# A change to a kernel

A Trainium2 kernel in Tile. Each change is traced through the code before it is run; then its result is given, and at the end why.

## The inputs

From the reference program:

~~~python
D_MODEL = 1024
BATCH = 1
SEQ = 1024
DEPTH = 2
N_MIXERS = 2
HEAD_DIM = 64
N_Q_HEADS = D_MODEL // HEAD_DIM
N_KV_HEADS = N_Q_HEADS // 4
GROUP = N_Q_HEADS // N_KV_HEADS
Q_DIM = N_Q_HEADS * HEAD_DIM
KV_DIM = N_KV_HEADS * HEAD_DIM
QKV_DIM = Q_DIM + 2 * KV_DIM
WINDOW = 128
BLOCK = 128
ROT_DIM = HEAD_DIM // 4
ROPE_THETA = 500000.0
NEG_INF = -1e30
HGRN_DK = 128
HGRN_HEADS = D_MODEL // HGRN_DK
HGRN_DV = D_MODEL // HGRN_HEADS
CHUNK = 64
D_FF = 4 * D_MODEL
NORM_EPS = 1e-5
N_ATTN_LAYERS = (DEPTH + N_MIXERS - 1) // N_MIXERS
N_HGRN_LAYERS = DEPTH // N_MIXERS
kernel_name = "hybrid_swa_sink_hgrn2_sqrelu"
_drawn_inputs = setup_inputs
def setup_inputs(seed: int = 0) -> dict:
    key = jax.random.key(seed)
    ks = jax.random.split(key, 16)
    f32 = jnp.float32
    def nrm(k, shape, scale):
        return jax.random.normal(k, shape, f32) * scale
    x = jax.random.normal(ks[0], (BATCH, SEQ, D_MODEL), f32)
    positions = jnp.broadcast_to(jnp.arange(SEQ, dtype=jnp.int32)[None, :], (BATCH, SEQ))
    return {
        "x": x,
        "positions": positions,
        "mix_norm": 1.0 + nrm(ks[1], (DEPTH, D_MODEL), 0.02),
        "mlp_norm": 1.0 + nrm(ks[2], (DEPTH, D_MODEL), 0.02),
        "final_norm": 1.0 + nrm(ks[3], (D_MODEL,), 0.02),
        "attn_w_qkv": nrm(ks[4], (N_ATTN_LAYERS, D_MODEL, QKV_DIM), D_MODEL ** -0.5),
        "attn_b_qkv": nrm(ks[5], (N_ATTN_LAYERS, QKV_DIM), 0.02),
        "attn_sinks": nrm(ks[6], (N_ATTN_LAYERS, N_Q_HEADS), 0.5),
        "attn_w_o": nrm(ks[7], (N_ATTN_LAYERS, Q_DIM, D_MODEL), Q_DIM ** -0.5),
        "hgrn_w_in": nrm(ks[8], (N_HGRN_LAYERS, D_MODEL, 4 * D_MODEL), D_MODEL ** -0.5),
        "hgrn_g_norm": 1.0 + nrm(ks[9], (N_HGRN_LAYERS, HGRN_HEADS * HGRN_DV), 0.02),
        "hgrn_w_o": nrm(ks[10], (N_HGRN_LAYERS, HGRN_HEADS * HGRN_DV, D_MODEL), D_MODEL ** -0.5),
        "hgrn_lower_bounds": nrm(ks[11], (DEPTH, HGRN_HEADS * HGRN_DK), 0.1),
        "mlp_w_up": nrm(ks[12], (DEPTH, D_MODEL, D_FF), D_MODEL ** -0.5),
        "mlp_w_down": nrm(ks[13], (DEPTH, D_FF, D_MODEL), D_FF ** -0.5),
    }
def setup_inputs(seed=0):
    import zlib
    import numpy as np
    out = dict(_drawn_inputs(seed))
    spreads = {}
    factors = {'mix_norm': 4.24,
     'final_norm': 8.943,
     'attn_sinks': 37.87,
     'hgrn_g_norm': 22.663,
     'hgrn_lower_bounds': 8.0,
     'mlp_norm': 5.717}
    for name, (base, spread) in spreads.items():
        noise = np.random.default_rng([zlib.crc32(name.encode()), seed]).standard_normal(out[name].shape)
        drawn = base * np.exp(spread * noise) if base else spread * noise
        out[name] = __import__('jax').numpy.asarray(drawn.astype(out[name].dtype))
    for name, factor in factors.items():
        out[name] = (out[name] * factor).astype(out[name].dtype)
    return out
~~~

## The kernel

This version passes the check below. Parts that the changes do not touch are left out, as marked.

~~~python
import heapq
from contextlib import ExitStack
import numpy as np
import concourse.bass as bass
import concourse.tile as tile
from concourse import mybir
from concourse.masks import make_identity
F32 = mybir.dt.float32
F32R = mybir.dt.float32r
I32 = mybir.dt.int32
AF = mybir.ActivationFunctionType
ALU = mybir.AluOpType
AX = mybir.AxisListType
P = 128
T = 1024
D = 1024
KT = D // P
NH = 2
TH = T // NH
# ... lines 20 to 22 left out
N_PAR = 6 * KT
NHQ = 16
NG = 4
HD = 64
# ... lines 27 to 34 left out
BUFS = {"a": 60, "t": 18, "m": 6, "sm": 8, "wr": 6, "wh": 5, "wl": 5, "p": 4, "q": 4}
# ... lines 36 to 42 left out
    def __init__(self, buf, steps=(), part=None):
        self.buf, self.steps, self.part = buf, steps, part
# ... lines 45 to 50 left out
    def bitcast(self, dt):
        return self._then("bitcast", (dt,), {})
# ... lines 53 to 69 left out
        self.freed, self.previous, self.read = 0.0, None, {}
# ... lines 71 to 94 left out
class Op:
    __slots__ = ("ways", "tail", "bufs", "first", "before", "after", "banks", "table", "rank", "form", "index",
                 "wait", "ready", "engine", "begin", "end", "late", "then")
# ... lines 98 to 111 left out
TABLES = {AF.Sqrt: "sqrt", AF.Sin: "sin", AF.Exp: "exp", AF.Tanh: "exp"}
# ... lines 113 to 121 left out
HK = KT // 2
# ... lines 123 to 125 left out
class Schedule:
# ... lines 127 to 130 left out
    def add(self, ways, outs, ins, tail=0.0, form=None, table=None):
        op = Op()
        op.ways, op.tail, op.form, op.table, op.index = ways, tail, form, table, len(self.ops)
        lead = self.lead
        if any(isinstance(v, View) and v.buf.tag == "p" for v in ins):
            lead = max(lead, EVACUATE)
        op.late = None
        at = len(self.ops) if self.group is None else self.group
        op.rank, op.after, op.first = (at - lead, len(self.ops)), [], []
        before, bufs = set(), {}
        for views, writes in ((ins, False), (outs, True)):
            for v in views:
                if isinstance(v, View):
                    bufs[v.buf] = None
                    before.update(v.buf.conflicts(v.part, writes))
        for views, writes in ((ins, False), (outs, True)):
            for v in views:
                if isinstance(v, View):
                    v.buf.note(op, v.part, writes)
        before.discard(op)
        op.bufs, op.before = list(bufs), list(before)
        op.banks = [v.buf for v in ins if isinstance(v, View) and v.buf.tag in "pq"]
        for b in op.bufs:
            if b.uses == 0:
                op.first.append(b)
                self.tags.setdefault((id(b.pool), b.tag), []).append(b)
            b.uses += 1
            b.users.append(op)
        for o in before:
            o.after.append(op)
        self.ops.append(op)
# ... lines 162 to 267 left out
    def backward(self, done):
        end = max(op.end for op in done)
        place, heaps, free_at = {}, {e: [] for e in ENGINES}, dict.fromkeys(ENGINES, end)
        for k, op in enumerate(done):
            place[op], op.then, op.wait, op.late = k, [], 0, end
# ... lines 273 to 289 left out
        def push(op):
            heapq.heappush(heaps[op.engine], (-op.late, -place[op], op))
# ... lines 292 to 294 left out
        while any(heaps.values()):
            e = max((e for e in ENGINES if heaps[e]), key=lambda e: min(free_at[e], heaps[e][0][2].late - heaps[e][0][2].tail))
            _, _, op = heapq.heappop(heaps[e])
            op.late = min(free_at[e], op.late - op.tail) - op.ways[e][1]
            if e == "PE":
                op.late = min(op.late, op.begin)
            free_at[e] = op.late
            for o, gap in behind[op]:
                o.late = min(o.late, op.late - gap)
# ... lines 304 to 306 left out
        for op in done:
            if op.engine != "PE":
                op.rank = (op.late, op.index)
# ... lines 310 to 329 left out
class Net:
    def __init__(self, ctx, tc, io):
        self.nc, self.io = tc.nc, io
        self.s = Schedule()
        self.n = 0
        self.x = None
        self.pool = ctx.enter_context(tc.tile_pool(name="sb", bufs=1))
        self.pp = ctx.enter_context(tc.tile_pool(name="ps", bufs=1, space=bass.MemoryType.PSUM))
# ... lines 338 to 343 stand in the diff
        self.memset(self.mean, 1.0 / D)
        self.eps = self.const((P, 1))
        self.memset(self.eps, EPS)
        zero = self.t(F32, (P, P))
        self.memset(zero, 0.0)
        self.warm(zero)
        self.ident = self.const((P, P))
        self.square = [self.const((P, BPH)) for _ in range(NH)]
        self.op("Pool", nc.gpsimd.affine_select, [self.ident], [zero], 300,
                self.ident, zero, [[-1, P]], ALU.not_equal, 1.0, base=0, channel_multiplier=1)
    def warm(self, zero, n=WARM, tag="p", cost=430.0):
        ps = self.psum(tag)
# ... lines 356 to 360 left out
    def const(self, shape, dt=F32):
        return self.tile(f"c{self.n}", 1, shape, dt)
    def a(self, dt=F32, shape=(P, TH)):
        return self.tile("a", BUFS["a"], shape, dt)
    def t(self, dt=F32, shape=(P, TH), tag="t"):
        return self.tile(tag, BUFS[tag], shape, dt)
    def psum(self, tag="p"):
        return self.tile(tag, BUFS[tag], (P, TH), F32, self.pp)
    def op(self, engine, fn, outs, ins, cost, *args, tail=0.0, form=None, table=None, **kw):
        self.s.add({engine: self.call(fn, *args, **kw) + (cost,)}, outs, ins, tail, form, table)
# ... lines 371 to 374 left out
    def keep(self, v):
        d = self.tile(f"d{self.n}", 1, (P, TH), F32, self.dram)
        self.dma(d, v, 4 * P * TH)
        return d
    def dma(self, out, in_, nbytes, least=450.0, late=0.0):
        tail = LOAD if isinstance(out, View) and out.buf.tag[0] != "d" else STORE
        self.op("SP", self.nc.sync.dma_start, [out], [in_], max(least, nbytes / 320.0), out, in_, tail=tail + late)
    def dma_add(self, out, y):
        self.op("Pool", self.nc.gpsimd.dma_start, [out], [out, y], 900.0, out, y, accum_op=ALU.add, tail=SUM)
    def dma_sum(self, out, x, *more):
        self.dma(out, x, 4 * P * TH)
        for y in more:
            self.dma_add(out, y)
    def memset(self, out, value, e="DVE", late=()):
        self.op(e, self.engine(e).memset, [out], list(late), 300, out, value)
    def engine(self, e):
        return self.nc.gpsimd if e == "Pool" else self.nc.vector
    def act(self, out, in_, func, n=TH, bias=None, scale=1.0, accum=None, more=0.0):
        kw, cost = {}, (52 if in_.buf.tag in "pq" else 94) + n * 0.834 + more
        if bias is not None:
            kw["bias"] = bias
            cost += 95
        if not isinstance(scale, float):
            cost += 95
        if accum is not None:
            kw["accum_out"] = accum
            cost += 95
        self.op("ACT", self.nc.scalar.activation, [out] + [accum] * (accum is not None), [in_, bias, scale], cost,
                out, in_, func, scale=scale, table=TABLES.get(func), **kw)
    def copy(self, out, in_, n=TH, engines=("ACT",), psum=True, more=0.0):
        ways = {"ACT": self.call(self.nc.scalar.copy, out, in_) + ((52 if psum else 94) + n * 0.834 + more,)}
        ways["DVE"] = self.call(self.nc.vector.tensor_copy, out, in_) + (70 + n * (1.04 if psum else 0.52),)
        self.s.add({e: ways[e] for e in engines}, [out], [in_])
    def tt(self, e, out, x, y, alu, n=TH, more=0.0):
        cost = {"DVE": 70 + n * 1.04 + more, "Pool": 147 + n * 2.105}
        engines = ("DVE",) if e == "any" else (e,)
        ways = {e: self.call(self.engine(e).tensor_tensor, out, x, y, alu) + (cost[e],) for e in engines}
        self.s.add(ways, [out], [x, y])
    def stt(self, out, x, scalar, y, op0, op1, n=TH, more=0.0):
        self.op("DVE", self.nc.vector.scalar_tensor_tensor, [out], [x, scalar, y], 70 + n * 1.04 + more + 60 * isinstance(scalar, View),
                out, x, scalar, y, op0, op1)
    def ts(self, e, out, x, s1, s2, op0, op1=None, n=TH, psum=False):
        cost = 68 + n * (1.04 if psum else 0.52) if e == "DVE" else 176 + n * 3.33
        cost += 60 * (isinstance(s1, View) and e == "DVE")
        rest = () if op1 is None else (op1,)
        self.op(e, self.engine(e).tensor_scalar, [out], [x, s1, s2], cost, out, x, s1, s2, op0, *rest)
    def mm(self, out, lhsT, rhs, start, stop, n=TH, rate=1.0, form="whole", late=(), **kw):
        cost = FULL.get(n, n / 2.25 + 4) if rate == 1.0 else n * rate / 2.4 + 4
        self.op("PE", self.nc.tensor.matmul, [out], [lhsT, rhs, *late], cost, out, lhsT, rhs, start=start, stop=stop, form=form, **kw)
# ... lines 424 to 428 left out
    def transpose(self, out, in_):
        self.op("PE", self.nc.tensor.transpose, [out], [in_, self.ident], 109, out, in_, self.ident, form="whole")
    def gain(self, which, kt):
        return self.par[:, which * KT + kt : which * KT + kt + 1]
    def raw(self, src):
        r = self.tile("wr", BUFS["wr"], (P, TH), F32)
        self.dma(r, src, 4 * P * TH)
        return r
    def weight_split(self, z, first=0, engines=("ACT",), parts=False):
        hi, lo = (self.tile(tag, BUFS[tag], (P, TH), F32R) for tag in ("wh", "wl"))
        c, n = slice(first, TH), TH - first
        if parts:
            for i, part in enumerate(PAIR):
                self.copy(hi[:, part].only(i), z[:, part], TH // 2, engines[i : i + 1], False)
        else:
            self.copy(hi[:, c], z[:, c], n, engines, False)
        self.tt("any", lo[:, c], z[:, c], hi[:, c].bitcast(F32), ALU.subtract, n)
        return hi, lo
# ... lines 447 to 451 left out
    def blocks(self, w):
        return [(hi[:, c : c + P], lo[:, c : c + P]) for hi, lo in w for c in range(0, TH, P)]
    def split(self, src, new=None, sign=1.0):
        hi, lo = ((new or self.a)(F32R) for _ in range(2))
        if sign > 0:
            self.copy(hi, src, TH, psum=False)
            self.tt("any", lo, src, hi.bitcast(F32), ALU.subtract)
        else:
            self.act(hi, src, AF.Copy, scale=sign)
            self.stt(lo, src, sign, hi.bitcast(F32), ALU.mult, ALU.subtract)
        return hi, lo
    def load_x(self, halves=range(NH)):
        self.x = self.x or [[None] * NH for _ in range(KT)]
        for hf in halves:
            for kt in range(KT):
                self.x[kt][hf] = self.a()
                self.dma(self.x[kt][hf], self.io["x"][hf, kt], 4 * P * TH)
# ... lines 469 to 477 left out
    def token_rstd(self, acc, inner=1.0, outer=1.0, n=TH, keep=False, more=(), busy=(0, 0)):
        ps = self.psum("q")
        nb = n // P
        parts = [acc, *more]
        for i, z in enumerate(parts):
            self.s.group = len(self.s.ops)
            for j in range(nb):
                first, last = (j == 0, j == nb - 1) if more else (True, True)
                for b in range(0, P, QB):
                    self.mm(ps[b : b + QB, j : j + 1], z[:, j * P + b : j * P + b + QB], self.mean, i == 0 and first,
                            i == len(parts) - 1 and last, QB, 1.28, "columns", skip_group_check=bool(more))
            self.s.group = None
            if busy[i > 0]:
                self.warm(self.ident, busy[i > 0], "q", 217.0)
        v, y, z = (self.t(F32, (P, BPH), "sm")[:, :nb] for _ in range(3))
        self.ts("DVE", v, ps[:, :nb], inner, EPS, ALU.mult, ALU.add, 4)
        self.act(y, v, AF.Sqrt, 4)
        self.op("DVE", self.nc.vector.reciprocal, [y], [y], 100, y, y)
        self.tt("DVE", z, y, y, ALU.mult, 4)
        self.stt(z, v, -0.5 * outer, z, ALU.mult, ALU.mult, 4)
        if keep:
            y, r = self.const((P, BPH)), y
        else:
            r = y
# ... lines 502 to 508 stand in the diff
                self.pool.tile([P, TH], F32, tag=f"{tag}_{k}", name=f"{tag}_first{k}", bufs=1)
    def spread(self, y, n=TH, r=None):
        r = (r or self.psum("q"))[:, :n]
        for j in range(n // P):
            self.mm(r[:, j * P : j * P + P], y[:, j : j + 1].to_broadcast([P, P]), self.ident, True, True, P, 4)
        return r
    def rstd(self, acc, inner=1.0, outer=1.0, n=TH):
        return self.spread(self.token_rstd(acc, inner, outer, n), n)
    def scaled(self, which, hf):
        h = []
        for kt in range(KT):
            x, gain = self.x[kt][hf], self.gain(which, kt)
            hi, lo = self.a(F32R), self.a(F32R)
            if which == hf == kt == 0:
                for i, c in enumerate(PAIR):
                    self.act(hi[:, c].only(i), x[:, c].only(i), AF.Copy, TH // 2, scale=gain)
            else:
                self.act(hi, x, AF.Copy, scale=gain)
            self.stt(lo, x, gain, hi.bitcast(F32), ALU.mult, ALU.subtract)
            h.append((hi, lo))
        total = self.sum_squares([self.x[kt][hf] for kt in range(KT)])
# ... lines 530 to 533 left out
    def square_relu(self, m, hf, c, psum):
        r = c
        if psum:
            r = self.t()
            self.act(r, c, AF.Relu)
            self.stt(r, c, 0.0, r, ALU.max, ALU.mult)
        else:
            on_dve = self.call(self.nc.vector.scalar_tensor_tensor, c, c, 0.0, c, ALU.max, ALU.mult)[0]
            steps = [self.call(self.nc.scalar.activation, c, c, func)[0] for func in (AF.Relu, AF.Square)]
            def on_act():
                for step in steps:
# ... lines 545 to 553 stand in the diff
        self.tt("DVE", self.square[hf], y, y, ALU.mult, 4)
        self.spill(hf)
# ... lines 556 to 601 stand in the diff
        yield from self.begin(2 + layer)
        if not layer:
            self.weigh(0)
    def mlp_second(self):
        self.first = [self.pair_first(m) for m in range(FIRSTS[self.layer])]
        x = self.finish(2 + self.layer, keep=True)
        if not self.layer:
# ... lines 609 to 615 left out
    def strassen_weights(self, first, second, done=(), inner=()):
# ... lines 617 to 620 left out
        self.tt("any", s2, s1, a[0, 0], ALU.subtract)
        self.tt("any", s3, a[0, 0], a[1, 0], ALU.subtract)
        self.tt("any", s4, a[0, 1], s2, ALU.subtract)
        order = [(1, a[0, 0]), (5, s1), (2, a[0, 1]), (6, s2), (3, s4), (7, s3), (4, a[1, 1])]
        order = [(name, z) for name, z in order if name not in done]
        own = {2: a[0, 1], 3: s4, 5: s1}
        for leaf, rows, names, places in inner:
            if rows:
                up, low = (z if isinstance(z, View) else own[z] if isinstance(z, int) else self.raw(z) for z in rows)
# ... lines 630 to 632 left out
                self.tt("any", upper[:, R], upper[:, L], up[:, L], ALU.subtract, 2 * P)
                self.tt("any", lower[:, L], up[:, L], low[:, L], ALU.subtract, 2 * P)
                self.tt("any", lower[:, R], up[:, R], upper[:, R], ALU.subtract, 2 * P)
                self.rows[leaf] = {"12": up, "56": upper, "73": lower, "4": low}
            for name, place in zip(names, places):
                order.insert(place, ((leaf, name), self.rows[leaf][name]))
        self.fourth, self.fifth = s4, s1
# ... lines 640 to 646 stand in the diff
            self.dma(z, kept[j], 4 * P * TH)
            u.append(z)
        L, R = slice(0, 2 * P), slice(2 * P, TH)
        part = lambda x, c, k: tuple(z[:, c].only(k) for z in x)
        x, t = {1: [part(own[j], L, "L") for j in range(2)]}, [self.t() for _ in range(2)]
# ... lines 652 to 658 stand in the diff
                f(z[:, c], j)
        each(t[0], lambda z, j: self.tt("any", z, u[j][:, R], u[j][:, L], ALU.subtract, 2 * P))
        if not homes:
            for name, parts in list(x.items()):
                x[name] = [self.tile(f"d{self.n}", 1, (P, TH), F32, self.dram) for _ in range(2)]
                for d, halves in zip(x[name], zip(*parts)):
                    for c, z in zip((L, R), halves):
                        self.dma(d[:, c].only(c.start), z.bitcast(F32), 4 * P * 2 * P)
            split(5, t[0])
        else:
# ... lines 669 to 676 stand in the diff
        each(t[0], lambda z, j: self.tt("any", z, u[j + 2][:, L], z, ALU.subtract, 2 * P))
        split(4, t[0])
        each(t[1], lambda z, j: self.tt("any", z, u[j + 2][:, R], u[j][:, R], ALU.subtract, 2 * P))
        split(7, t[1])
        return x
    def inner_products(self, leaf, w, x, sums, steps, fresh=()):
        main, side = (self.psum()[:, : 2 * P] for _ in range(2))
# ... lines 684 to 687 left out
        for step in steps:
            for name in step:
                ps, tile, first, start, (i, c) = of[name]
                y = x[name]
                if len(y) == 2 and isinstance(y[0], View):
                    got = [self.t(F32R) for _ in y]
                    for z, k in zip(got, y):
                        self.dma(z.bitcast(F32), k, 4 * P * TH)
# ... lines 696 to 708 left out
    def pair_first(self, m):
# ... lines 710 to 713 left out
        main, own, u1 = self.psum("q"), self.psum(), self.t()
        self.product(main, w[0], self.b[1], True)
        self.copy(u1, main)
        self.product(own, w[1], self.b[2], True)
        self.tt("DVE", u1, own, u1, ALU.add)
        self.square_relu(m, 0, u1, False)
        return main
    def pair(self, m, x, leaves):
# ... lines 722 to 748 left out
        main = self.first[m] if begun else self.psum("q")
        side = self.psum() if m < FIRSTS[self.layer] - 2 else self.psum("q")
# ... lines 751 to 763 left out
        elif not begun:
            own = self.psum()
            self.product(main, w[1], x[1], True)
            u1 = read(main)
            self.product(own, w[2], x[2], True)
            self.tt("DVE", u1, own, u1, ALU.add)
# ... lines 770 to 794 left out
        if leaves and last:
            u3 = self.t()
            z4 = self.inner_products(4, w, self.quarters[4], [self.sums[4][-1][1], u3], ((1, 2), (6,), (5, 7), (3, 4)))
            next(z4)
        self.product(main, w[7], x[7], False)
        if leaves and last:
            next(z4)
            self.copy(u3, main)
        else:
            u3 = read(main)
# ... lines 805 to 807 left out
        if odd or not leaves:
            upper_right(p5, m + half, u3)
        else:
            self.sums[5].append((m + half, u3))
# ... lines 812 to 823 left out
        self.sums[4].append((m + half, u3))
# ... lines 825 to 829 left out
            for n, u in self.sums[3][-2:]:
                self.square_relu(n, 1, u, False)
            for n, u in self.sums[4][-2:]:
                self.square_relu(n, 0, u, False)
    def mlp(self, cut):
        x = self.mlp_second()
        for m in range(MT // 2):
# ... lines 837 to 843 stand in the diff
            self.pair(m, x, m >= INNER[self.layer])
            if self.layer and m == 1:
                self.weigh(0)
                self.weigh(1)
        yield from self.down(cut)
    def hidden(self, i, hf, p):
        z = self.t()
        self.dma(z, self.hid[p + i * MT // 2, hf], 4 * P * TH)
        return z
    def operands(self, name, p, T, S, held=False):
        a = lambda i, k: self.raw(self.io["down"][self.layer, k, p, :, i])
        h = lambda i, hf: self.hidden(i, hf, p)
        def sum_of(tile, x, y, alu=ALU.subtract):
            self.tt("any", tile, x, y, alu)
# ... lines 858 to 880 left out
        got = self.split(w) if held else self.weight_split(w), self.split(x)
# ... lines 882 to 884 left out
    def down(self, cut):
        n, ahead = MT // 2, 2
        T, S, y = {}, {}, {}
        main = [self.psum("q") for _ in range(HK)]
        side = [self.psum() for m in range(HK)]
# ... lines 890 to 900 left out
        def run_pass(names, held=0, kept=()):
            ws, todo = {}, list(range(n))
            for p in range(n):
                while todo and todo[0] <= p + ahead or (todo and todo[0] >= n - held and p >= n - held - 1):
                    q = todo.pop(0)
                    for name in names:
                        ws[name, q] = self.operands(name, q, T, S, q >= n - held or (name, q) in kept)
                if p < n - held:
                    products([name for name in names if (name, p) not in kept], [p], ws, True, n - held - 1)
            return ws
        def scaled_sum(hf, out, z, tokens=slice(0, TH)):
# ... lines 912 to 916 left out
        def residual(m, hf):
            z = self.a()
            self.dma(z, self.x[m][hf], 4 * P * TH)
            return z
        ws = run_pass((1, 5), kept=[(5, n - 1)])
# ... lines 922 to 933 left out
        for hf in range(NH):
            self.copy(self.r[hf], self.spread(self.square[hf], r=side[hf]))
# ... lines 936 to 974 left out
        for tokens in PAIR:
            for m in range(HK):
                products((3,), range(n - held, n), ws, False, n - 1, tokens, [m])
                scaled_sum(1, self.x[m][1], side[m][:, tokens], tokens)
            yield 1, tokens
    def rope_tables(self):
        n = T // NCH
        pos = self.const((P, n), I32)
        self.dma(pos, self.io["pos"], 4 * P * n)
        late = self.x[KT // 2][0]
        posf, ang = self.const((P, n)), self.const((P, n))
        row, pair, freq = self.const((P, 1), I32), self.const((P, 2)), self.const((P, 2))
        self.op("Pool", self.nc.gpsimd.iota, [row], [late], 300, row, pattern=[[0, 1]], base=0, channel_multiplier=1)
        for i, f in enumerate(INV_FREQ):
            k = i // 2 * QB
            self.memset(freq[k : k + QB, i % 2 : i % 2 + 1].only(i), f, "Pool", [late])
        self.ts("DVE", row, row, NCH.bit_length() - 1, 1, ALU.logical_shift_right, ALU.bitwise_and, 1)
        self.op("DVE", self.nc.vector.tensor_copy, [pair[:, 1:]], [row], 100, pair[:, 1:], row)
        self.ts("DVE", pair[:, :1], pair[:, 1:], -1.0, 1.0, ALU.mult, ALU.add, 1)
        self.tt("DVE", freq, freq, pair, ALU.mult, 2)
        self.tt("DVE", freq[:, :1], freq[:, :1], freq[:, 1:], ALU.add, 1)
        freq = freq[:, :1]
        self.op("DVE", self.nc.vector.tensor_copy, [posf], [pos], 100, posf, pos)
        self.ts("DVE", ang, posf, freq, None, ALU.mult, None, n)
        self.trig = []
        for shift in (0.25, 0.0):
            turns, r = self.const((P, n)), self.const((P, n))
            self.ts("DVE", turns, ang, float(0.5 / np.pi), shift, ALU.mult, ALU.add, n)
            self.ts("DVE", turns, turns, MAGIC, MAGIC, ALU.add, ALU.subtract, n)
            self.stt(r, turns, -TWO_PI[0], ang, ALU.mult, ALU.add, n)
            self.stt(r, turns, -TWO_PI[1], r, ALU.mult, ALU.add, n)
            self.stt(r, turns, -TWO_PI[2], r, ALU.mult, ALU.add, n)
            if shift:
                self.ts("DVE", r, r, float(np.pi / 2), None, ALU.add, None, n)
            self.ts("DVE", r, r, PI_DOWN, -PI_DOWN, ALU.min, ALU.max, n)
            self.act(r, r, AF.Sin, n)
            self.trig.append(r)
        minus = self.const((P, n))
        self.ts("DVE", minus, self.trig[1], -1.0, None, ALU.mult, None, n)
        kept = []
        for z in (self.trig[0], self.trig[1], minus):
            d = self.tile(f"d{self.n}", 1, (P, n), F32, self.dram)
            self.dma(d, z, 4 * P * n)
            kept.append(d)
        self.trig = kept
    def table(self, hf, keys):
# ... lines 1021 to 1027 left out
        for z, k, d in ((cos, 0, 0), (cos, half, 0), (sin, 0, 2), (sin, half, 1)):
            src = self.trig[d].rearrange("(i c) t -> i (c t)", i=h)[:, hf * TH : hf * TH + TH]
            self.dma(z[k : k + n].only(k), src.unsqueeze(1).to_broadcast([h, n // h, TH]), 4 * n * TH, 600.0, 5300.0)
        return cos, sin
    def attention_constants(self):
        self.sink = self.const((P, NHQ))
        self.dma(self.sink, self.io["sinks"].partition_broadcast(P), 4 * P * NHQ)
        W = NG * HD
        self.bias_v, self.bias = self.const((P, W)), self.const((P, 10))
        self.dma(self.bias_v, self.io["bv"].partition_broadcast(P), 4 * P * W)
        self.dma(self.bias, self.io["bqk"], 4 * P * 10)
        self.ts("DVE", self.bias[:, 2:], self.bias[:, 2:], HD**-0.5, None, ALU.mult, None, 8)
        diff = self.t(I32, (P, P))
        self.op("Pool", self.nc.gpsimd.iota, [diff], [], 300, diff, pattern=[[1, P]], base=0, channel_multiplier=-1)
        self.prev_mask = self.const((P, P), I32)
        self.ts("DVE", self.prev_mask, diff, 0, None, ALU.is_gt, None, P)
        self.own_t = self.const((P, P))
        self.ts("DVE", self.own_t, diff, 0, None, ALU.is_ge, None, P)
        self.neg = self.const((P, 1))
        self.memset(self.neg, NEG)
# ... lines 1048 to 1050 left out
    def channels(self, ps, r, bias, tables=None):
        z, hi, lo = self.t(), self.t(F32R), self.t(F32R)
        self.tt("DVE", z, ps, r, ALU.mult)
        if tables is None:
            self.act(hi, z, AF.Identity, bias=bias)
            self.stt(lo, z, bias, hi.bitcast(F32), ALU.add, ALU.subtract)
            return hi, lo
# ... lines 1058 to 1066 left out
        self.copy(hi, y, TH, psum=False)
        self.tt("DVE", lo, y, hi.bitcast(F32), ALU.subtract)
        return hi, lo
    def keys(self, hf, ps, r, tables):
# ... lines 1071 to 1075 left out
        read = lambda s: [f"{hf}{s}{d}" for d in (0, ROT, ROT // 2, 3 * ROT // 2, 2 * ROT)]
        rows = self.dk.rearrange("(g s d) t -> g s d t", g=NG, s=2)
        for i, (first, end) in enumerate(K_SPANS):
# ... lines 1079 to 1083 left out
            for g in range(NG):
                src = [rows[g, s][:, a * P : b * P].only(*read(s)) for s in range(2)]
                for k in range(0, P, HD):
                    self.dma(ks[g][k : k + HD, c].bitcast(F32).only(*((m, k) for m in range(a, b))), src[0], 4 * HD * n, 600.0, 800.0)
                self.dma(kl[g][:HD, c].bitcast(F32).only(*range(a, b)), src[1], 4 * HD * n, 600.0, 800.0)
    def rows_out(self, d, heads, parts, pieces, hf=None):
        for s, z in enumerate(parts):
            for rows, first in pieces:
# ... lines 1092 to 1096 left out
                self.dma(to, z[rows].bitcast(F32), 4 * n * TH, 600.0, 1600.0 if len(pieces) == 1 else 4800.0)
# ... lines 1098 to 1103 left out
    def k_tiles(self, i):
        if self.ks[i] is None:
            late = [] if i else [self.x[KT - 1][0]]
            self.ks[i] = [self.a(F32R) for _ in range(NG)]
            self.kl[i] = [self.a(F32R) for _ in range(NG)]
            for z in self.kl[i]:
                self.memset(z[HD:].bitcast(F32).only("o"), 0.0, "Pool", late)
            if K_SPANS[i][0] < 0:
                for z in self.ks[i]:
                    self.memset(z[:, :P].bitcast(F32).only((-1, 0), (-1, HD)), 0.0, "Pool", late)
                for z in self.kl[i]:
                    self.memset(z[:HD, :P].bitcast(F32).only(-1), 0.0, "Pool", late)
        return self.ks[i], self.kl[i]
    def first_loads(self):
        ahead = []
        self.s.lead = LEAD
        self.x = [[None] * NH for _ in range(KT)]
        self.op("ACT", self.nc.scalar.dma_start, [self.par], [self.io["par"]], 100, self.par, self.io["par"], tail=3000.0)
        for kt in range(KT):
            if kt < BUFS["wr"]:
                c = kt % 2 * TH
                ahead.append(self.raw(self.io["wqkv"][0, kt // 2][:, c : c + TH]))
            x = self.x[kt][0] = self.a()
            if kt:
                self.dma(x, self.io["x"][0, kt], 4 * P * TH)
            else:
                for i, c in enumerate(PAIR):
                    self.dma(x[:, c].only(i), self.io["x"][0, kt][:, c], 4 * P * TH // 2)
        self.s.lead = 0
        return ahead
    def qkv(self, hf, h, r, ahead=()):
        W = NG * HD
        shares, tables = [self.a() for _ in range(2)], None
        for cg in range(3):
            if cg == 0:
                kp, vp = ([self.psum() for _ in range(2)] for _ in range(2))
            else:
                qp = [self.psum() for _ in range(4)]
            for kt in range(KT):
                self.s.lead = LEAD
                c = kt % 2 * TH
                known = cg == 0 and kt < len(ahead)
                raw = ahead[kt] if known else self.raw(self.io["wqkv"][cg, kt // 2][:, c : c + TH])
                start = kt == cg == hf == 0
                w = self.weight_split(raw, engines=("DVE", "ACT") if start else ("ACT",), parts=start)
                self.s.lead = 0
                hh, hl = h[kt]
                first, last = kt == 0, kt == KT - 1
                for b in range(BPH if cg == 0 else 0):
                    tok = slice(b * P, b * P + P)
                    hi = hh[:, tok].only(b // 2) if start else hh[:, tok]
                    self.mm3(vp[b // 2][:, b % 2 * W : b % 2 * W + W], (hi, hl[:, tok]), tuple(z[:, :W].only(0) if start else z[:, :W] for z in w), first and b % 2 == 0,
# ... lines 1156 to 1160 left out
            if cg == 0:
                total = self.spread(r)
                for z, scale in zip(shares, (1.0, HD**-0.5)):
                    self.act(z, total, AF.Copy, scale=scale)
# ... lines 1165 to 1171 left out
    def value(self, n, ps, r):
# ... lines 1173 to 1176 left out
        self.stt(v, ps, r, self.bias_v, ALU.mult, ALU.add, W)
        if n % 2 == 0:
            self.dv.append(self.a(F32, (P, 2, W)))
        if n:
            before = self.v[(n - 1) // 2][:, (n - 1) % 2].only(n - 1)
            self.tt("any", self.dv[n // 2][:, n % 2].only(n), v, before, ALU.subtract, W)
    def attend(self, hf, out):
        blocks = range(hf * BPH, hf * BPH + BPH)
        for gp in range(NG // 2):
            stacks = [[self.a(F32R) for _ in range(4)] for _ in range(2)]
            for k, z in enumerate(sum(stacks, [])):
                self.dma(z.bitcast(F32), self.dq[hf, gp][k * P : k * P + P], 4 * P * TH, late=1000.0)
            for e in range(2):
# ... lines 1190 to 1192 left out
                sign = 1.0 if hf == gp else -1.0
                for n in blocks[::4]:
# ... lines 1195 to 1198 left out
                    self.values(g, n, parts, out, sign)
    def values(self, g, n, parts, out, sign):
        both = [y for block in parts for y, v in block]
        po = [self.psum("q").rearrange("p (h s) -> p h s", h=2) for _ in range(2)]
# ... lines 1203 to 1207 left out
        for b in range(2):
            for j in range(2):
                self.act(out[g, j][:, b * 2 * P : b * 2 * P + 2 * P].only(n + 2 * b), po[b][:, j], AF.Copy, 2 * P, scale=sign)
    def attend_block(self, g, n, stacks):
# ... lines 1212 to 1216 left out
        self.ts("Pool", m[:, :, P : P + 1], self.sink[:, 4 * g : 4 * g + 4].unsqueeze(2), 1.0, None, ALU.mult, None, 4)
        scores = [self.psum("q").rearrange("p (h s) -> p h s", h=2) for _ in range(2)]
# ... lines 1219 to 1222 left out
        for jj, ps in enumerate(scores):
            mj = m[:, 2 * jj : 2 * jj + 2, :P].only(jj)
            self.copy(mj, ps[:, :, P:], 2 * P)
            prev = ps[:, :, :P] if n else self.neg.unsqueeze(2).to_broadcast([P, 2, P])
            mask = self.prev_mask.unsqueeze(1).to_broadcast([P, 2, P])
            self.op("DVE", self.nc.vector.copy_predicated, [mj], [mask, prev], 70 + 2 * P * 1.04, mj, mask, prev)
        mx, den = self.t(F32, (P, 4), "sm"), self.t(F32, (P, 4), "sm")
        self.op("DVE", self.nc.vector.tensor_reduce, [mx], [m], 610, mx, m[:, :, : P + 1], AX.X, ALU.max, negate=True)
# ... lines 1231 to 1235 left out
        pt = self.psum("q").rearrange("p (h s) -> p h s", h=4)
        for j in range(4):
            self.transpose(pt[:, j], m[:, j, :P])
        own, v = self.t(F32, (P, 4, P)), self.v[n // 2].only(n)[:, n % 2, g * HD : g * HD + HD]
        mask = self.own_t.unsqueeze(1).to_broadcast([P, 4, P])
        if n:
            y = self.t(F32, (P, 4, P))
            self.copy(y, pt)
            self.tt("any", own, y, mask, ALU.mult)
            parts = [(y, self.v[(n - 1) // 2].only(n - 1)[:, (n - 1) % 2, g * HD : g * HD + HD]),
                     (own, self.dv[n // 2].only(n)[:, n % 2, g * HD : g * HD + HD])]
        else:
            self.tt("DVE", own, pt, mask, ALU.mult)
            parts = [(own, v)]
        return parts
    def proj_weight(self, name, p, kept):
        a = lambda i, k: self.io["wo"][k, p, :, i]
        self.s.lead = LEAD
        if name in (1, 2, 4):
            z = self.raw(a(*{1: (0, 0), 2: (0, 1), 4: (1, 1)}[name]))
        elif name == 5:
            z = kept[p] = self.a()
            self.dma_sum(z, a(1, 0), a(1, 1))
        elif name == 6:
# ... lines 1260 to 1266 stand in the diff
        return w
    def o_proj(self, out, b):
        kept, ready, p1, p5, later, x = {}, {}, [], [], [], {k: [] for k in range(1, 8)}
        order = [(name, p) for name in (1, 2, 5, 3, 6, 7, 4) for p in range(HK)]
        main = [self.psum() for _ in range(HK)]
        b00, n10 = b
        for p in range(HK):
            x[1].append(self.split(b00[p]))
        for p in range(HK):
            x[2].append(self.split(n10[p], sign=-1.0))
        def product(name, bank, start, stop=True):
            more = {} if start else {"skip_group_check": True}
            todo = order.index((name, 0))
            for p in range(HK):
                for q in order[: todo + p + 1 + 1]:
                    if q not in ready:
                        ready[q] = self.proj_weight(*q, kept)
# ... lines 1284 to 1288 left out
        def residual(m, hf):
            z = self.a()
            self.dma(z, self.io["x"][hf, m], 4 * P * TH)
# ... lines 1292 to 1298 left out
        for m in range(HK):
            z = self.x[m][0] = residual(m, 0)
            self.tt("DVE", z, main[m], z, ALU.add)
            self.copy(main[m], p1[m], psum=False)
        n01 = [out[1][p // 2, p % 2] for p in range(HK)]
        t = b00
        for p in range(HK):
            self.dma_add(t[p], n01[p])
            x[5].append(self.split(t[p]))
        yield from product(5, main, False)
        for m in range(HK):
            z = p1[m]
            self.tt("DVE", z, main[m], z, ALU.subtract)
            p5.append(z)
        yield
        b11 = [out[1][2 + p // 2, p % 2] for p in range(HK)]
        for p in range(HK):
            self.dma_add(t[p], b11[p])
            x[6].append(self.split(t[p], sign=-1.0))
            x[3].append(self.split(b11[p]))
        for p in range(HK):
            self.dma_add(t[p], n10[p])
            x[4].append(self.split(t[p]))
            self.dma_add(b11[p], n01[p])
            x[7].append(self.split(b11[p]))
        side = [self.psum("q") for _ in range(HK)]
        yield from product(3, side, True)
        yield from product(6, main, False)
# ... lines 1327 to 1336 left out
        for m in range(HK):
            z = self.a()
            self.tt("DVE", z, p5[m], main[m], ALU.subtract)
            self.dma_add(z, self.io["x"][0, m + HK])
            later.append(z)
        for m in range(HK):
            z = self.x[m + HK][1] = residual(m + HK, 1)
            self.tt("DVE", z, z, main[m], ALU.subtract)
        yield from product(4, side, True)
        for m in range(HK):
            z = self.x[m + HK][0] = later[m]
            self.tt("DVE", z, z, side[m], ALU.subtract)
# ... lines 1349 to 1370 left out
    def hgrn_constants(self):
        bounds = self.const((P, 2 * KT))
        self.dma(bounds, self.io["lb"], 4 * P * 2 * KT)
        l0, l1 = (bounds[:, i * KT : i * KT + KT] for i in range(2))
        top, e0, e1, lb = (self.const((P, KT)) for _ in range(4))
        self.tt("DVE", top, l0, l1, ALU.max, KT)
        for e, l in ((e0, l0), (e1, l1)):
            self.tt("DVE", e, l, top, ALU.subtract, KT)
# ... lines 1379 to 1384 left out
        self.tt("DVE", lb, lb, e0, ALU.subtract, KT)
        self.f_mul, self.f_add = self.const((P, KT)), self.const((P, KT))
        self.ts("DVE", self.f_mul, lb, -0.5, 0.5, ALU.mult, ALU.add, KT)
# ... lines 1388 to 1392 left out
        self.ts("DVE", si, si, QB - 1, None, ALU.bitwise_and, None, QB)
        self.tt("DVE", bits, si, ti, ALU.bitwise_xor, QB)
        self.diag = self.const((P, QB))
        self.ts("DVE", self.diag, bits, 0, None, ALU.is_equal, None, QB)
        self.level_mask = []
        for lg in range(LEVELS):
            mask, later = self.const((P, QB), I32), self.t(I32, (P, QB))
            self.ts("DVE", mask, bits, lg, None, ALU.logical_shift_right, None, QB)
            self.ts("DVE", mask, mask, 1, None, ALU.is_equal, None, QB)
            self.ts("DVE", later, ti, 1 << lg, None, ALU.bitwise_and, None, QB)
            self.ts("DVE", later, later, 0, None, ALU.is_gt, None, QB)
            self.tt("DVE", mask, mask, later, ALU.mult, QB)
            self.level_mask.append(mask)
    def put_by(self, views):
        return [self.keep(v.bitcast(F32)) for v in views]
    def take_back(self, kept):
        views = [self.a(F32R) for _ in kept]
        for v, k in zip(views, kept):
            self.dma(v.bitcast(F32), k, 4 * P * TH)
        return views
    def fetched(self, operands):
        return [self.take_back(z) if isinstance(z, list) else z for z in operands]
    def two_first(self, which, e, x):
        self.s.lead = LEAD
        w = [self.weight_split(self.raw(self.io["win"][which[0], e][:, c : c + TH])) for c in (0, TH)]
        self.s.lead = 0
        main, own, y0 = self.psum(), self.psum(), self.t()
# ... lines 1420 to 1424 left out
    def two(self, which, e, x, out, begun=None):
        w = self.strassen_weights(*(self.io["win"][i, e] for i in which), (1, 2) if begun else ())
        main, y0 = begun or (self.psum(), self.t())
        side, own = self.psum(), begun or self.psum()
# ... lines 1429 to 1461 left out
        for hf in range(NH):
# ... lines 1463 to 1477 left out
        for hf in range(NH):
# ... lines 1479 to 1490 left out
    def recurrence(self, e, gates, totals, out):
        nc = self.nc
        NC = NH * BPH
# ... lines 1494 to 1507 left out
        def merge(lg, part):
            H = 1 << lg
# ... lines 1510 to 1521 left out
        late, bank = visit([(sum(qs, []), ks)])
        own = bank[:, : NC * 48].rearrange("p (c n s) -> p c n s", c=NC, s=3)
        for hf, (q, k) in enumerate(zip(qs, ks)):
# ... lines 1525 to 1529 left out
        self.op("DVE", nc.vector.tensor_tensor, [scores], [own, self.diag], 70 + NC * QB * 1.04, pairs(scores), own[:, :, :, :2],
                pairs(self.diag.unsqueeze(1).to_broadcast([P, NC, QB])), ALU.mult)
# ... lines 1532 to 1537 left out
        late, bank = visit([(sum(q1, []), k1), (q2, k2)])
        part = bank[:, : NC * QB // 2].rearrange("p (c t) -> p c t", c=NC)
        for hf, (q, k) in enumerate(zip(q1, k1)):
# ... lines 1541 to 1553 left out
        late, bank = visit([(qs, ks), (q4, k4)])
# ... lines 1555 to 1562 left out
        late, bank = visit([(q5, k5), (q6, k6)])
        top = bank[:, : NC * QB // 2].rearrange("p (c t) -> p c t", t=QB)
        cross = bank[:, TH // 2 :].rearrange("p (c t) -> p c t", t=CH)
        for hf, (q, k) in enumerate(zip(q5, k5)):
# ... lines 1567 to 1569 left out
        for hf, (q, k) in enumerate(zip(q6, k6)):
# ... lines 1571 to 1577 left out
        for hf in range(NH):
# ... lines 1579 to 1593 left out
        for hf, (q, k) in enumerate(zip(qs, ks)):
# ... lines 1595 to 1635 left out
    def first_double(self, qs, ks, tot, tots):
        n, new = TH // 2, []
        for hf in range(NH):
# ... lines 1639 to 1647 left out
    def second_double(self, qs, ks, tot, tots, at):
        n, new, out = TH // 4, [], ([], [])
        for hf in range(NH):
# ... lines 1651 to 1665 left out
    def double(self, H, qs, ks, tot, tots, at, apart=None):
        n, new, out = TH // (2 * H), [], ([], [])
        for hf in range(NH):
# ... lines 1669 to 1727 left out
    def hgrn_out(self, x, totals):
        kept, y, r = {}, {}, [self.a() for _ in range(NH)]
# ... lines 1730 to 1753 left out
        for hf in range(NH):
# ... lines 1755 to 1785 left out
        for kt in range(KT):
# ... lines 1787 to 1795 left out
        self.rs.append(self.token_rstd(self.sum_squares([self.x[kt][1] for kt in range(KT)]), keep=True))
# ... lines 1797 to 1801 left out
        before = iter(())
# ... lines 1803 to 1812 left out
    def final(self, hf, tokens=slice(0, TH)):
# ... lines 1814 to 1846 left out
    before = iter(())
# ... lines 1848 to 1852 left out
        before = unit
    run(before)
def layout(i):
    f = np.ascontiguousarray
    col = lambda v: v.reshape(-1, P).T
    par = np.concatenate(
# ... lines 1859 to 1903 left out
    for hf, _ in net.mlp(False):
# ... lines 1905 to 1907 left out
    for hf, tokens in net.mlp(True):
# ... lines 1909 to 1916 left out
~~~

## The check

Each version is built for the chip and then run in the instruction-level simulator with its race detector on. The run must end, and the outputs must be finite and agree with the reference within bounds. A version can fail by a data race, a semaphore race, a deadlock, NaN or inf, wrong values, a read of memory that it has not written, or a refusal by the build. The simulator fills memory that was never written with NaN and refuses most reads of bytes that still belong to an earlier tile. Tile gives a tile its slot at its first write; tiles of one tag take their slots in the order in which the code first writes them, while other ready work may be reordered; a deadlock over slots is found when the kernel is built. The race detector takes semaphore waits and drains, with what follows from them, as order. Queue order serves between TensorE's matmuls and transposes, except in the row-tile case below; on another engine it does not order a compute instruction's write after an earlier compute instruction's read, whatever the distance. It also counts as data races, when nothing orders them, two engines on one PSUM bank and 32-partition quadrant, reads included; two matmuls from different row tiles of one tiling mode into one bank and quadrant; and two Pool instructions in which different Q7 cores both read or both write the same 16 partitions, the cores being counted from each operand's start partition. A wait on an engine's compute instruction covers its earlier compute instructions. Most reads of SBUF or PSUM bytes last written under another tensor's name are refused, padding included.

## Change 1, to the kernel above

~~~diff
--- before.py
+++ after.py
@@ -338,6 +338,8 @@
         self.dram = ctx.enter_context(tc.tile_pool(name="dr", bufs=1, space=bass.MemoryType.DRAM))
         nc = self.nc
         self.par = self.const((P, N_PAR))
+        self.minus = self.const((P, N_PAR))
+        self.ts("DVE", self.minus, self.par, -1.0, None, ALU.mult, None, N_PAR)
         self.ones = self.const((P, P))
         self.memset(self.ones, 1.0)
         self.mean = self.const((P, 1))
@@ -502,7 +504,7 @@
         self.stt(y, z, 1.5 * outer, r, ALU.add, ALU.mult, 4)
         return y
     def lay_out(self):
-        for v in (self.par, self.ones, self.ident, self.prev_mask, self.mean, self.eps, self.neg, *self.square[:1]):
+        for v in (self.par, self.minus, self.ones, self.ident, self.prev_mask, self.mean, self.eps, self.neg, *self.square[:1]):
             v.buf.handle()
         for tag in ("a", "t", "wr", "wh", "wl"):
             for k in range(BUFS[tag]):
@@ -545,9 +547,9 @@
                     step()
             self.s.add({"ACT": (on_act, 2 * (94 + TH * 0.834) + 150)}, [c], [c])
         self.hid[m, hf] = self.keep(r)
-    def gained(self, which, kt, hf):
-        u = self.t()
-        self.act(u, self.x[kt][hf], AF.Copy, scale=self.gain(which, kt))
+    def gained(self, which, kt, hf, sign=1.0):
+        u, k = self.t(), which * KT + kt
+        self.act(u, self.x[kt][hf], AF.Copy, scale=self.gain(which, kt) if sign > 0 else self.minus[:, k : k + 1])
         return u
     def weigh(self, hf):
         y = self.token_rstd(self.sum_squares([self.x[kt][hf] for kt in range(KT)]))
@@ -556,46 +558,52 @@
     def begin(self, which):
         self.b, self.u = {k: [] for k in range(1, 8)}, []
         for kt in range(KT):
-            u = self.gained(which, kt, 0)
-            self.b[1 + kt // HK].append(self.split(u))
+            sign = 1.0 if kt < HK else -1.0
+            u = self.gained(which, kt, 0, sign)
+            self.b[1 + kt // HK].append(self.split(u, sign=sign))
             self.u.append(self.keep(u))
             yield
     def finish(self, which, upper_first=False, keep=False):
-        x, t, q01, q11 = self.b, [], [], []
+        x, t, n01, q11 = self.b, [], [], []
         self.u3, self.u5 = [], []
-        def stored(j):
-            z = self.t()
-            self.dma(z, self.u[j], 4 * P * TH)
-            return z
         def lower():
             for j in range(HK):
-                q01.append(self.gained(which, j, 1))
-                t.append(stored(j))
-                self.tt("any", t[j], q01[j], t[j], ALU.subtract)
-                x[5].append(self.split(t[j]))
+                n01.append(self.gained(which, j, 1, -1.0))
+                z = self.t()
+                self.dma(z, self.u[j], 4 * P * TH)
+                t.append(z)
+                self.tt("any", z, z, n01[j], ALU.add)
+                x[5].append(self.split(z, sign=-1.0))
                 if keep:
-                    self.u5.append(self.keep(t[j]))
+                    self.u5.append(self.keep(z))
         def upper():
             for j in range(HK):
                 q11.append(self.gained(which, j + HK, 1))
                 x[3].append(self.split(q11[j]))
                 if keep:
                     self.u3.append(self.keep(q11[j]))
+        def add(z, y):
+            if keep:
+                self.dma_add(z, y)
+            else:
+                if not isinstance(y, View) or y.buf.tag[0] == "d":
+                    d, y = y, self.t()
+                    self.dma(y, d, 4 * P * TH)
+                self.tt("any", z, z, y, ALU.add)
         for part in (upper, lower) if upper_first else (lower, upper):
             part()
         for j in range(HK):
-            self.tt("any", t[j], q11[j], t[j], ALU.subtract)
+            self.tt("any", t[j], q11[j], t[j], ALU.add)
             x[6].append(self.split(t[j]))
         for j in range(HK):
-            self.tt("any", q01[j], q11[j], q01[j], ALU.subtract)
-            x[7].append(self.split(q01[j]))
+            add(n01[j], q11[j])
+            x[7].append(self.split(n01[j]))
         self.u4 = []
         for j in range(HK):
-            z = stored(j + HK)
-            self.tt("any", z, z, t[j], ALU.subtract)
-            x[4].append(self.split(z))
+            add(t[j], self.u[j + HK])
+            x[4].append(self.split(t[j], sign=-1.0))
             if keep:
-                self.u4.append(self.keep(z))
+                self.u4.append(self.keep(t[j]))
         return x
     def mlp_first(self, layer):
         self.layer, self.hid, self.y = layer, {}, {}
@@ -640,7 +648,7 @@
         w = {name: self.weight_split(z, 2 * P * (isinstance(name, tuple) and name[1] == "4")) for name, z in order}
         self.s.lead = 0
         return w
-    def inner_operands(self, own, kept, homes, stream=False):
+    def inner_operands(self, own, kept, homes, stream=False, sign=-1.0):
         u = []
         for j in range(HK):
             z = self.t()
@@ -652,7 +660,7 @@
         x[2], x[3] = ([tuple(z[:, c] for z in own[j]) for j in range(2, HK)] for c in (L, R))
         new = self.t if stream else lambda dt: self.t(dt, tag=next(homes))
         def split(name, z):
-            y = self.split(z, new if homes else self.t)
+            y = self.split(z, new if homes else self.t, sign)
             x[name] = [tuple(v[:, c] for v in y) for c in (L, R)] if homes and not stream else self.put_by(y)
         def each(z, f):
             for j, c in enumerate((L, R)):
@@ -669,8 +677,12 @@
             x[5] = []
         for j, c in enumerate((L, R) if homes else ()):
             hi, lo = part(own[j], R, "R")
-            self.copy(hi, t[0][:, c], 2 * P, psum=False)
-            self.tt("any", lo, t[0][:, c], hi.bitcast(F32), ALU.subtract, 2 * P)
+            if sign > 0:
+                self.copy(hi, t[0][:, c], 2 * P, psum=False)
+                self.tt("any", lo, t[0][:, c], hi.bitcast(F32), ALU.subtract, 2 * P)
+            else:
+                self.act(hi, t[0][:, c], AF.Copy, 2 * P, scale=sign)
+                self.stt(lo, t[0][:, c], sign, hi.bitcast(F32), ALU.mult, ALU.subtract, 2 * P)
             x[5].append((hi, lo))
         each(t[0], lambda z, j: self.tt("any", z, u[j + 2][:, R], z, ALU.subtract, 2 * P))
         split(6, t[0])
@@ -837,7 +849,7 @@
             if m == INNER[self.layer]:
                 homes = iter(HOMES)
                 self.quarters = {2: self.inner_operands(self.b[2], self.u[HK:], homes),
-                                 3: self.inner_operands(self.b[3], self.u3, None),
+                                 3: self.inner_operands(self.b[3], self.u3, None, sign=1.0),
                                  4: self.inner_operands(self.b[4], self.u4, homes),
                                  5: self.inner_operands(self.b[5], self.u5, homes, True)}
                 self.sums, self.rows = {2: [], 3: [], 4: [], 5: []}, {}
@@ -1260,7 +1272,7 @@
             z = kept[p]
             self.dma_add(z, a(0, 0))
         else:
-            z = self.t(tag="m")
+            z = self.a()
             self.dma_sum(z, a(0, 0), a(1, 0), *((a(1, 1), a(0, 1)) if name == 3 else ()))
         w = self.weight_split(z)
         self.s.lead = 0
~~~

### Trace

Step 1. The diff, hunk by hunk.
- `__init__`: a new constant `self.minus` (P x 48 F32, 192 bytes per partition, its own tag) and a DVE `ts` that writes it from `self.par`.
- `lay_out`: `self.minus` joins the list of handles.
- `gained`: a `sign` argument; a negative sign takes the scale from a column of `self.minus`.
- `begin`: kt 4..7 produce a negated `u`, split with sign -1, and the negated `u` is kept in DRAM.
- `finish`: `n01` replaces `q01`, signs turn over, and `add` uses `dma_add` when `keep` is set. Tags: "t", "a" for the splits, and DRAM.
- `inner_operands`: a `sign` argument, default -1.0, for the splits of tags from `homes` or "t".
- `mlp`: leaf 3 passes `sign=1.0`.
- `proj_weight`: the last branch takes its tile from tag "a" rather than "m".

Step 2. Hunk 1. The new line is `self.ts("DVE", self.minus, self.par, -1.0, None, ALU.mult, None, N_PAR)`. Question: who writes `self.par` before this read? The line before it in the passing code is `self.par = self.const((P, N_PAR))`, and `const` is only `return self.tile(f"c{self.n}", 1, shape, dt)`, an allocation with no data. The one printed write of `par` is in `first_loads`: `self.op("ACT", self.nc.scalar.dma_start, [self.par], [self.io["par"]], 100, ...)`. That is a method of `Net` that `__init__` does not call, so it runs after `__init__` has finished.

Step 3. Could the private scheduler put the DMA ahead of the read? `ts` goes through `op` to `Schedule.add`, which runs in code order. For the `ts`, `before.update(v.buf.conflicts(v.part, writes))` sees a `par` buffer with no user, so `op.before` holds no writer; then `v.buf.note(op, v.part, writes)` records the read. When `first_loads` adds the DMA, `par` is an output, and its conflicts include the earlier reader, so the DMA gets the `ts` in its `before`. The edge is write after read: DMA after `ts`. The body of `conflicts` is left out, but even without that edge nothing makes the `ts` wait for the DMA. The negative `lead` rank of the DMA is only a priority: it cannot outrun an edge, and without one it still leaves the `ts` unordered behind it.

Step 4. What does the `ts` read? `par` is the buffer's first use there: `if b.uses == 0: op.first.append(b)`, so `par` enters its tag list by a read. No memset on `par` is printed; the memsets in `__init__` are on `ones`, `mean`, `eps` and `zero`. The 48 columns on 128 partitions are bytes that were never written. The simulator fills them with NaN. `lay_out` calls `v.buf.handle()`, which by its printed use gives the tile a handle but no data. Thus the DVE instruction reads unwritten memory, on every schedule in which the order of step 3 holds. If that read went through, `self.minus` would be all NaN and would reach the output through `gained`.

Step 5. Hunk 3, `gained`. `self.minus[:, k : k + 1]` with `which` up to 3 gives k at most 31, inside 48 columns. It is a [P, 1] F32 SBUF operand to an ACT activation, which the Trainium skill page on ScalarE allows as a per-partition scale. Legal in shape; its contents are the trouble of step 4.

Step 6. `begin` signs. kt = 0: sign 1, `u = g*x`, b[1] positive. kt = 4: `u = -g*x`; `split(u, sign=-1.0)` gives `hi = -u` and `lo = -u - hi`, so b[2] stays positive as before. kt = 7 is the same. `self.u[4:]` now holds negated values.

Step 7. `finish`, j = 0. Old t was q01 - u0. New `z` is u0 + n01 = u0 - q01, the negative; split with -1 gives the old x[5]. x[6]: old q11 - t, new q11 + t, equal. x[7]: old q11 - q01, new n01 + q11, equal. x[4]: old u4 - t6; new t6 + (-u4) is its negative, split with -1, equal. j = 3 follows the same pattern, with `self.u[7]`. `add` overwrites `n01[j]` only after the `tt` that made `t[j]` was added, and `t[j]` after the x[6] split, so the recorded conflicts order them. `dma_add` lists `out` both as input and output, issues from Pool, and accumulates into SBUF; the skill page on DMA ties accumulation to GpSimd. For `keep` unset, `y` with tag beginning "d" is fetched into a "t" tile, otherwise it is used directly.

Step 8. `inner_operands`. Leaves 2, 4 and 5 get `self.u[HK:]`, `self.u4` and `self.u5`, all negated now; every combination is linear, and sign -1 restores it in `split` and in the `act`/`stt` pair for x[5]. Leaf 3 gets `self.u3`, which `upper` keeps as positive `q11`, with `sign=1.0`. The four calls agree. The half width `2 * P` goes to the `n` positions of `act` and `stt`, so argument order holds.

Step 9. `proj_weight`: `self.a()` has shape (P, 512) F32, the same default shape as the "m" tile. Tag "a" has 60 slots. How many are live in `o_proj` depends on left-out lines, so the pressure cannot be totalled here. Tag "t" in `finish` holds 12 tiles for t, n01 and q11, plus one fetched tile, below 18 on the printed lines; the temporary `gained` and `stored` tiles are fewer than before.

Step 10. Weighing. The signs balance, the operands are legal, and tag "a" stays open only as pressure. The fault is the read of `par` in the constructor, ahead of its only load. It is an early DVE instruction with no predecessor, so it is met first. The forecast is a refused read of memory that was never written; a NaN report or a build complaint about the same read would be a less likely naming of it.

Verdict before the run: it reads memory that it has not written, or goes out of bounds (chance of passing: 3 in 100).

### Result

The version read memory that it had not written, or went out of bounds.

~~~text
RuntimeError: Attempt to read data for sbuf tensor c01_65 (id: 6) accessed memory that's uninitialized
~~~

## Trying a fix

Steps 2 to 4 found this fault. The message's sbuf tensor `c01_65` (id: 6) is likely the tile behind `self.par`, read by the added `ts` in `__init__`. The repair records that `ts` after the load in `first_loads`, so the negated gains stay.

~~~diff
--- before.py
+++ after.py
@@ -340,5 +340,4 @@
         self.par = self.const((P, N_PAR))
         self.minus = self.const((P, N_PAR))
-        self.ts("DVE", self.minus, self.par, -1.0, None, ALU.mult, None, N_PAR)
         self.ones = self.const((P, P))
         self.memset(self.ones, 1.0)
@@ -1143,4 +1142,5 @@
                     self.dma(x[:, c].only(i), self.io["x"][0, kt][:, c], 4 * P * TH // 2)
         self.s.lead = 0
+        self.ts("DVE", self.minus, self.par, -1.0, None, ALU.mult, None, N_PAR)
         return ahead
     def qkv(self, hf, h, r, ahead=()):
~~~

Recorded after the load, the `ts` gets a read-after-write edge from it, and `gained` then reads a filled `self.minus`. The patch adds no tile and no instruction to the change. One risk was hidden by the early stop: the new `dma_add` calls in `finish`. The signs balance in steps 6 to 8, so a pass is more likely than not. Chance of passing: 77 in 100.

The patched version passed the check.

The run confirms that the read was the fault and that the rest of the change, its tag "a" tile included, passes with it; no hunk was tested alone, and the patched version was not run on a chip. The patch cures the fault: the negation now follows the load that fills `par`. The order added is the one the data needs, nothing of the change is given up, and the printed code shows no second place to mend.

## Why change 1 failed

The deciding rule is that most reads of never-written memory are refused, this `ts`'s read of `par` among them; that such a read fails comes from the check's own description, and the order from the code. `add` takes its dependencies in code order, so a writer added later can wait for the read but cannot supply it. Before the change the printed uses of `par` as a gain are in methods that run after the constructor; the order of the calls is left out, but that version passed.

A chip would not be safe either (not run): `minus` would hold the negative of whatever those SBUF bytes held, and `gained` scales by it.

The trace in hindsight. The forecast before the first run was right, and steps 2 to 4 decided it.

Step 9 is loose in "plus one fetched tile", and false in "fewer than before" where `keep` is not set. Without `keep`, `add(t[j], self.u[j + HK])` takes a "t" tile for each of the four j, as `stored(j + HK)` did before, so the number of temporaries is the same; it is smaller only with `keep`.

The room under tag "a" rested on left-out lines; the patched version passed with that hunk in place. Step 3 goes too far where it says that the conclusion holds even without the write-after-read edge. Without that edge the private schedule could have issued the load first, and Tile would then have made the read wait for it, since Tile tracks dependencies in the order in which the instructions reach it. The conclusion rests on the edge, which comes from the left-out body of `conflicts`; the refused read agrees with it.

To carry over. When a change adds a read of a tile, find the load or other write that fills the bytes read and check that the code adds it before the new read; allocating the tile is not writing it.
